# A change to a kernel

A Trainium2 kernel in Tile. Each change is traced through the code before it is run; then its result is given, and at the end why.

## The inputs

From the reference program:

~~~python
D_MODEL = 1024
BATCH = 1
SEQ = 256
DEPTH = 2
SSD_HEADS = 16
SSD_HEAD_DIM = 64
SSD_WIDTH = SSD_HEADS * SSD_HEAD_DIM
SSD_GROUPS = 4
SSD_STATE = 128
CONV_K = 4
SSD_CHUNK = 128
CONV_DIM = SSD_WIDTH + 2 * SSD_GROUPS * SSD_STATE
ATT_HEADS = 16
ATT_HEAD_DIM = 64
ATT_WIDTH = ATT_HEADS * ATT_HEAD_DIM
ATT_BRANCHES = ((128, 1), (512, 4), (2048, 16))
BAND_BLOCK = 128
MIX_WIDTH = SSD_WIDTH + ATT_WIDTH
IN_PROJ = SSD_WIDTH + CONV_DIM + SSD_HEADS + 3 * ATT_WIDTH
D_FF = 2816
EPS = 1e-6
DEPTH_2 = 1
CONV_DIM_2 = 512
CONV_WIDTH = 31
GLA_HEADS = 4
GLA_DK = 128
GLA_DV = 256
GLA_LOWRANK = 16
GLA_TAU = 16.0
GLA_CHUNK = 64
QK_DIM = GLA_HEADS * GLA_DK
V_DIM = GLA_HEADS * GLA_DV
N_BRANCH = 2
N_GROUPS = 4
EXPERTS_PER_GROUP = 8
N_EXPERTS = N_GROUPS * EXPERTS_PER_GROUP
TOP_K = 2
D_EXPERT = 512
N_MOD = 6
IN_SIZES = (2 * CONV_DIM_2, QK_DIM, QK_DIM, V_DIM, V_DIM, GLA_LOWRANK, N_BRANCH * D_MODEL)
_drawn_inputs = setup_inputs
def setup_inputs(seed=0):
    out = dict(first_inputs(seed))
    for name, value in second_inputs(seed + 1).items():
        if name != "x":
            out[name + "_2"] = value
    return out
def setup_inputs(seed=0):
    import zlib
    import numpy as np
    out = dict(_drawn_inputs(seed))
    spreads = {}
    factors = {'ffn1_norm': 3.5,
     'd_skip': 5.963,
     'ssd_norm': 3.205,
     'q_norm': 8.0,
     'k_norm': 8.0,
     'ffn2_norm': 5.293,
     'b_ada_2': 4.612,
     'g_norm1_2': 6.376,
     'b_dw_2': 64.0,
     'g_conv_ln_2': 64.0,
     'b_conv_ln_2': 200.0,
     'b_conv_pw_2': 157.92,
     'w_a2_2': 3.524,
     'b_a2_2': 34.582,
     'g_gla_norm_2': 8.0,
     'g_norm2_2': 5.044,
     'b_router_g_2': 22.965,
     'b_router_e_2': 80.078}
    for name, (base, spread) in spreads.items():
        noise = np.random.default_rng([zlib.crc32(name.encode()), seed]).standard_normal(out[name].shape)
        drawn = base * np.exp(spread * noise) if base else spread * noise
        out[name] = __import__('jax').numpy.asarray(drawn.astype(out[name].dtype))
    for name, factor in factors.items():
        out[name] = (out[name] * factor).astype(out[name].dtype)
    return out
~~~

## The kernel

This version passes the check below. Parts that the changes do not touch are left out, as marked.

~~~python
from contextlib import ExitStack
from itertools import chain
import concourse.bass as bass
import concourse.tile as tile
from concourse import mybir
from concourse.bass import ds
from concourse._compat import with_exitstack
F32 = mybir.dt.float32
F32R = mybir.dt.float32r
I32 = mybir.dt.int32
U8 = mybir.dt.uint8
AF = mybir.ActivationFunctionType
ALU = mybir.AluOpType
AX = mybir.AxisListType
PSUM = bass.MemoryType.PSUM
DRAM = bass.MemoryType.DRAM
P = 128
D = 1024
KD = D // P
DFF = 2816
KF = DFF // P
EPS = 1e-6
BIG = 1e30
NEXP = 32
RC = 0.375**0.2
CAP = 64
RAWB = 4
HLB = 3
# ... lines 29 to 31 left out
BATCH = 4
GR = 1
WK = 5
LAG = 2
def paced(gen, start, every):
    for _ in range(start):
        yield
    for _ in gen:
        for _ in range(every):
            yield
class Kern:
    def __init__(self, ctx, tc, a, out, dbg=None):
        self.ctx, self.tc, self.nc, self.a, self.out = ctx, tc, tc.nc, a, out
        self.dbg = dbg or {}
        self.uid = 0
        self.bg = []
        self.units = 0
        self.mod_n = 0
    def dump(self, name, ap):
        if name in self.dbg:
            self.nc.gpsimd.dma_start(self.dbg[name], ap)
    def nm(self, s):
        self.uid += 1
        return f"{s}_{self.uid}"
    def t(self, pool, shape, tag, dtype=F32, bufs=None):
        kw = {} if bufs is None else {"bufs": bufs}
        return pool.tile(shape, dtype, tag=tag, name=self.nm(tag), **kw)
    def rsqrt(self, src, n, scale, pool=None):
        nc, pool = self.nc, pool or self.small
        m = self.t(pool, [P, n], "nw_m")
        md = m.rearrange("p (a b) -> p a b", a=src.shape[1]) if len(src.shape) == 3 else m
        nc.vector.tensor_scalar(md, src, scale, EPS, op0=ALU.mult, op1=ALU.add)
        t = self.t(pool, [P, n], "nw_t")
        y = self.t(pool, [P, n], "nw_y", bufs=6)
# ... lines 66 to 77 left out
    def tick(self):
        for item in list(self.bg):
            for _ in range(item[1]):
                if next(item[0], self) is self:
                    self.bg.remove(item)
                    break
    def beside(self, gen, rate=1):
        item = (gen, rate)
        self.bg.append(item)
        return item
    def drain(self, item=None):
        for it in [item] if item else list(self.bg):
            for _ in it[0]:
                pass
            if it in self.bg:
                self.bg.remove(it)
    def load_row(self, pool, src, n, tag, bufs=None, queue=None):
        g = self.t(pool, [P, n], tag, bufs=bufs)
        (queue or self.nc.gpsimd).dma_start(g, src.to_broadcast([P, n]))
        return g
    def split(self, r, n, w):
        nc = self.nc
        pool, n_hl = self.hl_ring[self.units % len(self.hl_ring)]
        self.units += 1
        hi = self.t(pool, [P, 2, 512], "hi", F32R, bufs=n_hl)
        lo = self.t(pool, [P, 2, 512], "lo", F32R, bufs=n_hl)
        if n > 2:
            hi, lo = (
                x.rearrange("p a b -> p (a b)").rearrange("p (k n) -> p k n", n=w) for x in (hi, lo)
            )
        h, l = hi[:, :n, :w], lo[:, :n, :w]
        nc.scalar.activation(h, r, AF.Copy)
        nc.vector.tensor_tensor(l, r, h.bitcast(F32), op=ALU.subtract)
        return h, l
    def raw(self):
        pool, n_raw = self.raw_ring[self.nraw % len(self.raw_ring)]
        self.nraw += 1
        return self.t(pool, [P, 4, 512], "raw", bufs=n_raw)
    def rings(self, raws, hls):
        self.nraw, self.units = 0, 0
        self.raw_ring = [(p, n) for p, n in raws for _ in range(n)]
        self.hl_ring = [(p, n) for p, n in hls for _ in range(n)]
    def wstream(self, src, n0, w, k_lo=0, k_hi=None):
        nc = self.nc
        k_hi = k_hi or src.shape[0] // P
        view = src.rearrange("(k p) n -> p k n", p=P)
        kr = 2048 // w if w == 256 else 4
        for k0 in range(k_lo, k_hi, kr):
            kn = min(kr, k_hi - k0)
            raw = self.raw()
            if kr > 4:
                raw = raw.rearrange("p a b -> p (a b)").rearrange("p (k n) -> p k n", n=w)
            step = kr // 2 if self.nraw == 1 else kr
            for s0 in range(0, kn, step):
                s1 = min(s0 + step, kn)
                nc.sync.dma_start(raw[:, s0:s1, :w], view[:, k0 + s0 : k0 + s1, n0 : n0 + w])
            for s0 in range(0, kn, kr // 2):
                sn = min(kr // 2, kn - s0)
                hi, lo = self.split(raw[:, s0 : s0 + sn, :w], sn, w)
                for s in range(sn):
                    yield k0 + s0 + s, hi[:, s, :], lo[:, s, :]
                self.tick()
    def gemm_x(self, src, n0, w, xh, xl, k_lo=0, k_hi=None, ps=None):
        nc = self.nc
        kt = src.shape[0] // P
        ps = ps or [self.t(self.mm, [P, 512], "mm") for _ in range(2)]
        for kc, hi, lo in self.wstream(src, n0, w, k_lo, k_hi):
            for t in range(2):
                sl = slice(t * P, (t + 1) * P)
                nc.tensor.matmul(ps[t][:, :w], xh[:, kc, sl], hi, start=kc == 0, stop=False)
                nc.tensor.matmul(ps[t][:, :w], xh[:, kc, sl], lo, start=False, stop=False)
                nc.tensor.matmul(ps[t][:, :w], xl[:, kc, sl], hi, start=False, stop=kc == kt - 1)
        return ps
    def gemm_w(self, src, n0, w, xh, xl):
        nc = self.nc
        kt = src.shape[0] // P
        nch = w // P
        n = xh.shape[2]
        for c0 in range(0, nch, 2):
            ps = [self.t(self.mm, [P, 512], "mm") for _ in range(2)]
            for kc, hi, lo in self.wstream(src, n0 + c0 * P, 256):
                for c in range(2):
                    sl = slice(c * P, (c + 1) * P)
                    o = ps[c][:, :n]
                    nc.tensor.matmul(o, hi[:, sl], xh[:, kc, :], start=kc == 0, stop=False)
                    nc.tensor.matmul(o, hi[:, sl], xl[:, kc, :], start=False, stop=False)
                    nc.tensor.matmul(o, lo[:, sl], xh[:, kc, :], start=False, stop=kc == kt - 1)
            for c in range(2):
                yield c0 + c, ps[c][:, :n]
    def split_T(self, src, n, dst_h, dst_l, c0, t):
        nc = self.nc
        pt = self.t(self.tp, [P, 4, P], "tp")
        for j in range(n):
            nc.tensor.transpose(pt[:, j, :], src[:, j * P : (j + 1) * P], self.ident)
        h = dst_h[:, c0 : c0 + n, t * P : (t + 1) * P]
        l = dst_l[:, c0 : c0 + n, t * P : (t + 1) * P]
        nc.scalar.activation(h, pt[:, :n, :], AF.Copy)
        nc.vector.tensor_tensor(l, pt[:, :n, :], h.bitcast(F32), op=ALU.subtract)
    def prep_begin(self, gain_src, queue=None):
        if callable(gain_src):
            self.gain, self.dst, self.xgs = gain_src()
        else:
            self.gain = self.load_row(self.gpool, gain_src, D, "gain", queue=queue)
            self.dst, self.xgs = (self.xh, self.xl), None
        self.ss = self.t(self.small, [P, 2, 2], "ss", bufs=2)
    def prep_late(self, halves):
        for xg, t, nb in halves:
            self.split_T(xg, 4, *self.dst, nb * 4, t)
        yield
    def prep_half(self, t, nb, late=None):
        nc = self.nc
        sl = slice(nb * 512, (nb + 1) * 512)
        xg = self.t(self.tmp, [P, 512], "xg") if self.xgs is None else self.xgs[:, t, sl]
        nc.vector.tensor_mul(xg, self.x[:, t, sl], self.gain[:, sl])
        sq = self.t(self.tmp, [P, 512], "sq", bufs=1)
        nc.scalar.activation(sq, self.x[:, t, sl], AF.Square, accum_out=self.ss[:, t, nb : nb + 1])
        if late is None:
            self.split_T(xg, 4, *self.dst, nb * 4, t)
        else:
            late.append((xg, t, nb))
    def prep_end(self):
        nc = self.nc
        s = self.t(self.small, [P, 2], "ss2", bufs=2)
        nc.vector.tensor_add(s, self.ss[:, :, 0], self.ss[:, :, 1])
        self.rstd = self.rsqrt(s, 2, 1.0 / D)
    def residual(self, t, nb, ps, scale):
        sl = slice(nb * 512, (nb + 1) * 512)
        self.nc.vector.scalar_tensor_tensor(
            self.x[:, t, sl], ps, scale, self.x[:, t, sl], op0=ALU.mult, op1=ALU.add
        )
    def turn_h(self, hs, n, hh, hl, c0):
        for t in range(2):
            self.split_T(hs[t], n, hh, hl, c0, t)
            yield
    def ffn(self, wg, wu, wd, next_gain, background=None):
        nc = self.nc
        rstd = self.rstd
        with self.tc.tile_pool(name=self.nm("ffn"), bufs=1, reuse_waits="tile") as pool:
            hh = self.t(pool, [P, KF, 256], "hh", F32R)
            hl = self.t(pool, [P, KF, 256], "hl", F32R)
            for n0 in range(0, DFF, 512):
                w = min(512, DFF - n0)
                pg = self.gemm_x(wg, n0, w, self.xh, self.xl)
                sg = []
                for t in range(2):
                    s = self.t(pool, [P, 512], "sg", bufs=3)
                    nc.scalar.activation(s[:, :w], pg[t][:, :w], AF.Silu, scale=rstd[:, t : t + 1])
                    sg.append(s)
                pu = self.gemm_x(wu, n0, w, self.xh, self.xl)
                hs = []
                for t in range(2):
                    h = self.t(pool, [P, 512], "h", bufs=3)
                    hs.append(h)
                    nc.vector.scalar_tensor_tensor(
                        h[:, :w], pu[t][:, :w], rstd[:, t : t + 1], sg[t][:, :w],
                        op0=ALU.mult, op1=ALU.mult,
                    )
                self.beside(self.turn_h(hs, w // P, hh, hl, n0 // P))
                if background:
                    background(pool)
            if next_gain is not None:
                self.prep_begin(next_gain)
            late = []
            for nb in range(2):
                ps = self.gemm_x(wd, nb * 512, 512, hh, hl)
                for t in range(2):
                    self.residual(t, nb, ps[t], 0.5)
                    if next_gain is not None:
                        self.prep_half(t, nb, late if nb else None)
            if next_gain is not None:
                self.prep_end()
                self.beside(self.prep_late(late))
    def mixer(self, i, next_gain):
        nc, a = self.nc, self.a
        w_in = a["w_in"][i]
        rstd = self.rstd
        tc = self.tc
        with tc.tile_pool(name=self.nm("mix"), bufs=1, reuse_waits="tile") as pool:
            cw, dtb, alog, dsk, qg, kg = self.params
            nrmw = self.load_row(self.gpool, a["ssd_norm"][i : i + 1, :], D, "gain")
            rb = self.t(pool, [P, 256], "rb")
            rbs = self.beside(self.rms_row(pool, rstd, rb))
            xs = self.t(pool, [P, 2, D], "xs")
            BT = self.t(pool, [P, 4, 256], "BT")
            CT = self.t(pool, [P, 4, 256], "CT")
            Bk = self.t(pool, [P, 4, P], "Bk")
            dt = self.t(pool, [P, 2, 16], "dt")
            adt = self.t(pool, [P, 2, 16], "adt")
            for nb in range(4):
                pads = []
                for c, pc in self.gemm_w(w_in, D + nb * 512, 512, self.xh, self.xl):
                    if rbs:
                        self.drain(rbs)
                        rbs = None
                    pad = self.t(pool, [P, 272], "pad", bufs=5)
                    nc.gpsimd.memset(pad[:, 0:3], 0.0)
                    nc.vector.tensor_mul(pad[:, 3:259], pc, rb)
                    pads.append(pad)
                if nb == 0:
                    dts = self.beside(self.step_sizes(pool, w_in, rb, dt, adt, dtb, alog))
                conv = self.conv_steps(pool, nb, pads, cw, xs, BT, CT, Bk), 1
                if nb < 3:
                    self.bg.append(conv)
            cath = self.t(pool, [P, 16, 256], "cath", F32R)
            catl = self.t(pool, [P, 16, 256], "catl", F32R)
            self.drain(dts)
            scan = self.beside(chain(conv[0], self.ssd(pool, dt, adt, xs, BT, CT, Bk, dsk)))
            att = self.qkv(pool, w_in, rstd, qg, kg, 0)
            self.drain()
            self.beside(self.attend(pool, att, cath, catl, 0))
            ssg = self.z_gate(pool, w_in, rstd, xs)
            self.drain()
            self.beside(self.ssd_out(xs, ssg, nrmw, cath, catl))
            att = self.qkv(pool, w_in, rstd, qg, kg, 1)
            self.drain()
            self.beside(self.attend(pool, att, cath, catl, 1))
            self.prep_begin(next_gain)
            w_out = a["w_out"][i]
            ps = [[self.t(self.mm, [P, 512], "mm") for _ in range(2)] for _ in range(2)]
            for nb in range(2):
                self.gemm_x(w_out, nb * 512, 512, cath, catl, 0, 8, ps[nb])
            self.drain()
            late = []
            for nb in range(2):
                self.gemm_x(w_out, nb * 512, 512, cath, catl, 8, 16, ps[nb])
                for t in range(2):
                    self.residual(t, nb, ps[nb][t], 1.0)
                    self.prep_half(t, nb, late if nb else None)
            self.prep_end()
            self.beside(self.prep_late(late))
    def mixer_params(self, i):
        nc, a, dc = self.nc, self.a, self.dc
# ... lines 310 to 325 left out
        yield
    def rms_row(self, pool, rstd, rb):
        nc = self.nc
        yield
        rbp = self.t(self.tp, [P, 512], "tp")
        for t in range(2):
            dg = self.t(pool, [P, P], "dg", bufs=2)
            nc.vector.tensor_scalar(dg, self.ident, rstd[:, t : t + 1], None, op0=ALU.mult)
            nc.tensor.matmul(rbp[:, t * P : (t + 1) * P], self.ones, dg, start=True, stop=True)
        nc.scalar.activation(rb, rbp[:, :256], AF.Copy)
        yield
    def conv_steps(self, pool, nb, pads, cw, xs, BT, CT, Bk):
        nc = self.nc
        def turn(j, so):
            if j < 8:
                pt = self.t(self.tp, [P, 2, 256], "tp")
                for t in range(2):
                    nc.tensor.transpose(pt[:, t, :P], so[:, t * P : (t + 1) * P], self.ident)
                nc.scalar.activation(xs[:, :, j * P : (j + 1) * P], pt[:, :, :P], AF.Copy)
            elif j < 12:
                pt = self.t(self.tp, [P, 512], "tp")
                nc.tensor.transpose(pt[:, :P], so[:, 0:P], self.ident)
                nc.scalar.activation(Bk[:, j - 8, :], pt[:, :P], AF.Copy)
        done = []
        for c in range(4):
            j, pad = nb * 4 + c, pads[c]
            acc = self.t(pool, [P, 256], "s1", bufs=6)
            nc.scalar.activation(acc, pad[:, 0:256], AF.Copy, scale=cw[:, j : j + 1])
            for k in range(1, 4):
                tap = cw[:, k * 16 + j : k * 16 + j + 1]
# ... lines 356 to 362 left out
            else:
                so = CT[:, j - 12, :]
            nc.scalar.activation(so, acc, AF.Silu, bias=cw[:, 64 + j : 65 + j])
            done.append((j, so))
            if c >= 2:
                turn(*done.pop(0))
            yield
        for x in done:
            turn(*x)
            yield
    def step_sizes(self, pool, w_in, rb, dt, adt, dtb, alog):
        nc = self.nc
        w = self.t(pool, [P, 2 * KD, 16], "s1", bufs=6)[:, :KD, :]
# ... lines 376 to 381 left out
        nc.scalar.activation(wh, w, AF.Copy)
        nc.gpsimd.tensor_tensor(wl, w, wh.bitcast(F32), op=ALU.subtract)
        yield
        pd = self.t(self.ax, [P, 512], "ax")
        for kc in range(KD):
            o = pd[:16, :256]
            nc.tensor.matmul(o, wh[:, kc, :], self.xh[:, kc, :], start=kc == 0, stop=False)
            nc.tensor.matmul(o, wh[:, kc, :], self.xl[:, kc, :], start=False, stop=False)
            nc.tensor.matmul(o, wl[:, kc, :], self.xh[:, kc, :], start=False, stop=kc == KD - 1)
        dT = self.t(pool, [P, 256], "s1", bufs=6)[:16, :]
        nc.vector.tensor_mul(dT, pd[:16, :256], rb[:16, :])
        yield
        pt = self.t(self.ax, [P, 2, 256], "ax")
# ... lines 395 to 401 left out
        u = self.t(pool, [P, 2, 16], "dtu")
        nc.scalar.activation(u, ab, AF.Exp, scale=-1.0)
        yield
        l1 = self.log1p_small(pool, u)
# ... lines 406 to 425 left out
    def ssd(self, pool, dt, adt, xs, BT, CT, Bk, dsk):
# ... lines 427 to 438 left out
        def heads(x):
            return x.rearrange("p (h e) -> p h e", h=4)
        def bc(x, g):
            return x[:, g * 4 : g * 4 + 4].unsqueeze(2).to_broadcast([P, 4, 64])
# ... lines 443 to 461 left out
        def decays(g, c):
# ... lines 463 to 471 left out
            M = self.t(pool, [P, 4, P], "wk", bufs=WK)
            nc.scalar.activation(M, psg, AF.Exp)
            X = self.t(pool, [P, 320], "X", bufs=2)
# ... lines 475 to 479 left out
        def result(g, c):
            gs = slice(g * 256, (g + 1) * 256)
            cbm, prev = st[g]
            M, X = st[g, c]
# ... lines 484 to 497 left out
        for i in range(9):
# ... lines 499 to 504 left out
            yield
    def z_gate(self, pool, w_in, rstd, y):
        nc = self.nc
        ssg = self.t(self.small, [P, 2, 4], "ssg", bufs=2)
        for nb in range(2):
            pz = self.gemm_x(w_in, nb * 512, 512, self.xh, self.xl)
            for t in range(2):
                sl = slice(nb * 512, (nb + 1) * 512)
                z = self.t(pool, [P, 512], "q", bufs=3)
                nc.scalar.activation(z, pz[t], AF.Silu, scale=rstd[:, t : t + 1])
                nc.vector.tensor_mul(y[:, t, sl], y[:, t, sl], z)
                for g in range(2 * nb, 2 * nb + 2):
                    sq = self.t(self.tmp, [P, 512], "sq", bufs=1)
                    nc.scalar.activation(
                        sq[:, :256], y[:, t, g * 256 : (g + 1) * 256], AF.Square, accum_out=ssg[:, t, g : g + 1]
                    )
        return ssg
    def ssd_out(self, y, ssg, nrmw, cath, catl):
# ... lines 523 to 525 left out
        for t in range(2):
# ... lines 527 to 532 left out
            for nb in range(2):
                yield
                self.split_T(y[:, t, nb * 512 : (nb + 1) * 512], 4, cath, catl, nb * 4, t)
        self.dump("yssd", y)
    def qkv(self, pool, w_in, rstd, qg, kg, nb):
        nc = self.nc
        qT = self.t(pool, [P, 8, 256], "qT")
        kT = self.t(pool, [P, 4, 256], "kT")
        vz = self.t(pool, [P, 2, 8, P], "vz")
        halves = (slice(0, 64), slice(64, 128))
        for hh in range(2):
            nc.gpsimd.memset(qT[halves[1 - hh], hh::2, :], 0.0)
            nc.gpsimd.memset(vz[:, :, hh::2, halves[1 - hh]], 0.0)
        parts = [(qT, qg, 3088 + nb * 512, 0, 8, 0), (kT, kg, 4112 + nb * 512, 0, 8, 0)]
        for dst, gain, col, h0, nh, skip in parts:
            pq = self.gemm_x(w_in, col, 512, self.xh, self.xl)
            post = self.beside(self.qk_post(pool, pq, rstd, qT if dst is qT else None, kT, gain, h0, nh, skip))
            next(post[0])
        pv = self.gemm_x(w_in, 5136 + nb * 512, 512, self.xh, self.xl)
        for t in range(2):
            for hh, b in enumerate(halves):
                nc.scalar.activation(
                    vz[:, t, hh::2, b], pv[t].rearrange("p (h e) -> p h e", h=8)[:, hh::2, :],
                    AF.Copy, scale=rstd[:, t : t + 1],
                )
        return qT, kT, vz
    def qk_post(self, pool, pq, rstd, qT, kT, gain, h0, nh, skip):
        nc = self.nc
        w, n = nh * 64, nh // 2
        halves = (slice(0, 64), slice(64, 128))
        hs = self.t(self.small, [P, 2, 8], "hs", bufs=2)
        raws = []
        for t in range(2):
            q = self.t(pool, [P, 512], "q", bufs=3)
            nc.scalar.activation(q[:, :w], pq[t][:, skip : skip + w], AF.Copy, scale=rstd[:, t : t + 1])
            sq = self.t(self.tmp, [P, 512], "sq", bufs=1)
            nc.scalar.activation(sq[:, :w], q[:, :w], AF.Square)
            nc.vector.tensor_reduce(
                hs[:, t, :nh], sq[:, :w].rearrange("p (h e) -> p h e", h=nh), axis=AX.X, op=ALU.add
            )
            raws.append(q)
        yield
        rq = self.rsqrt(hs[:, :, :nh], 2 * nh, 1.0 / 64)
        for t in range(2):
            q3 = raws[t][:, :w].rearrange("p (h e) -> p h e", h=nh)
# ... lines 578 to 581 left out
        for t in range(2):
# ... lines 583 to 586 left out
            if qT is None:
                nc.scalar.activation(kT[:, h0 // 2 : h0 // 2 + n, ts], pt[:, :n, :], AF.Copy, scale=gain)
            else:
                for hh, b in enumerate(halves):
                    nc.scalar.activation(
                        qT[b, h0 + hh : h0 + 2 * n : 2, ts], pt[b, :n, :], AF.Copy, scale=gain[b, :]
                    )
            yield
    def attend(self, pool, att, cath, catl, nb):
# ... lines 596 to 599 left out
        def scores(h):
# ... lines 601 to 604 left out
            S = self.t(pool, [P, 4, P], "wk", bufs=WK).rearrange("p a b -> p (a b)")
            mx = self.t(self.small, [P, 2], "mx", bufs=4)
            for t, sl in tiles:
                nc.vector.tensor_tensor_reduce(
                    out=S[:, sl], in0=pS[:, sl], in1=self.amask[:, sl], scale=1.0, scalar=-3e38,
                    op0=ALU.add, op1=ALU.max, accum_out=mx[:, t : t + 1],
                )
# ... lines 612 to 621 left out
        def turned(h):
            S = st["S", h]
            pT = self.t(self.tp, [P, 4, P], "tp")
            for q in range(3):
                nc.tensor.transpose(pT[:, q, :], S[:, q * P : (q + 1) * P], self.ident)
            PT = self.t(pool, [P, 4, P], "wk", bufs=WK)
            nc.vector.tensor_copy(PT[:, :3, :], pT[:, :3, :])
            st["PT", h] = PT
        def values(h):
            hp, hh = divmod(h, 2)
            j = 8 + 4 * nb + hp
            PT = st["PT", h]
# ... lines 634 to 651 left out
    def mod_begin(self):
        nc, a = self.nc, self.a
        cc = self.t(self.tmp, [P, 512], "xg")[:, :KD]
        nc.sync.dma_start(cc, a["c_2"].rearrange("o (p k) -> (o p) k", p=P))
        self.cact = self.t(self.const, [P, KD], "cact")
        nc.scalar.activation(self.cact, cc, AF.Silu)
        self.modd = self.t(self.dram, [1, 8 * D], "modd")
    def mod_step(self, pool):
# ... lines 660 to 681 left out
        self.beside(self.mod_end(pool, acc, b, n, n0))
    def mod_end(self, pool, acc, b, n, n0):
        nc = self.nc
        br = self.t(pool, [1, 512], "mbias")
        nc.gpsimd.dma_start(br, b[0:1, n0 : n0 + 512])
        hi = self.t(pool, [P, 512], "mhi", F32R)
        lo = self.t(pool, [P, 512], "mlo", F32R)
        nc.scalar.activation(hi, acc, AF.Copy)
        nc.vector.tensor_tensor(lo, acc, hi.bitcast(F32), op=ALU.subtract)
# ... lines 691 to 693 left out
        nc.tensor.matmul(pm, self.onesr, hi, start=True, stop=False)
# ... lines 695 to 697 left out
    def mod_row(self, pool, idx, tag, bufs=None):
        return self.load_row(pool, self.modd[0:1, idx * D : (idx + 1) * D], D, tag, bufs)
    def mod_gain(self, pool, idx, gain_src, tag):
        s = self.mod_row(pool, idx, tag, bufs=2)
        g = self.load_row(pool, gain_src, D, tag, bufs=2)
        self.nc.vector.scalar_tensor_tensor(s, s, 1.0, g, op0=ALU.add, op1=ALU.mult)
        return s
    def mixer2_begin(self, ctx):
        nc, a = self.nc, self.a
        keep = self.keep = ctx.enter_context(self.tc.tile_pool(name="mix2", bufs=1, reuse_waits="tile"))
# ... lines 708 to 710 left out
        def make():
            gain = self.mod_gain(self.gpool, 1, a["g_norm1_2"], "gain")
            sh = self.t(keep, [KD, P], "shr")
            nc.gpsimd.dma_start(sh, self.modd[0:1, 0:D].rearrange("o (k p) -> (o k) p", p=P))
            pt = self.t(self.tp, [P, 512], "tp")
            nc.tensor.transpose(pt[:, :KD], sh, self.ident[:KD, :KD])
            sT = pt[:, :KD].unsqueeze(2).to_broadcast([P, KD, 2])
            h = self.oh[:, :, 256:258]
            nc.scalar.activation(h, sT, AF.Copy)
            nc.vector.tensor_tensor(self.ol[:, :, 256:258], sT, h.bitcast(F32), op=ALU.subtract)
            return gain, (self.oh, self.ol), sr
        return make
    def norm1(self):
        nc = self.nc
        sh1 = self.mod_row(self.gpool, 0, "gain")
        for nb in range(2):
            for t in range(2):
                sl = slice(nb * 512, (nb + 1) * 512)
                u = self.t(self.tmp, [P, 512], "xg")
                nc.vector.scalar_tensor_tensor(
                    u, self.xgs[:, t, sl], self.rstd[:, t : t + 1], sh1[:, sl], op0=ALU.mult, op1=ALU.add
                )
                self.split_T(u, 4, self.xh, self.xl, nb * 4, t)
                yield
    def mixer2(self):
        nc, a, tc = self.nc, self.a, self.tc
        w_in = a["w_in_2"][0]
        with ExitStack() as outer:
# ... lines 739 to 743 left out
            keep2 = gates.enter_context(tc.tile_pool(name="mix2a", bufs=1, reuse_waits="tile"))
            pool = inner.enter_context(tc.tile_pool(name="mix2b", bufs=1, reuse_waits="tile"))
            cl = self.t(keep2, [P, 4, 256], "cl", F32R)
            gt = self.t(keep2, [P, 2, D], "gt")
            V = self.t(keep2, [P, 2, D], "V")
# ... lines 749 to 801 left out
            A = []
# ... lines 803 to 893 left out
    def router_load(self, pool):
        nc, a = self.nc, self.a
        w = self.t(self.s2, [P, 324], "wr")
        self.wr = w[:, :288].rearrange("p (k n) -> p k n", n=36)
        self.rbias = w[:, 288:324]
        nc.gpsimd.dma_start(self.wr[:, :, 0:4], a["w_router_g_2"][0].rearrange("(k p) n -> p k n", p=P))
        nc.gpsimd.dma_start(self.wr[:, :, 4:36], a["w_router_e_2"][0].rearrange("(k p) n -> p k n", p=P))
        nc.gpsimd.dma_start(self.rbias[:, 0:4], a["b_router_g_2"].to_broadcast([P, 4]))
        nc.gpsimd.dma_start(self.rbias[:, 4:36], a["b_router_e_2"].to_broadcast([P, 32]))
    def router_begin(self, pool):
        nc = self.nc
        G = self.t(pool, [P, 2, D], "sr")
# ... lines 906 to 935 left out
        nc.scalar.activation(e1, e1, AF.Exp, scale=-1.0)
# ... lines 937 to 939 left out
    def gla_scores(self, pool, qT, kT, g, out):
# ... lines 941 to 944 left out
        S = self.t(pool, [P, 4, 256], "gS")
        nc.gpsimd.memset(S, 0.0)
        Pf = g
        def place(lhs, rhs, lvl):
            for t in range(2):
                sl = slice(t * P, (t + 1) * P)
                pa = self.t(self.ax, [P, 4, P], "ax")
                for h in range(4):
                    nc.tensor.matmul(pa[:, h, :], lhs[:, h, sl], rhs[:, h, sl], start=True, stop=True)
                nc.vector.copy_predicated(
                    Ad[:, t], self.gmask[:, lvl : lvl + 1, :].to_broadcast([P, 4, P]), pa
                )
# ... lines 957 to 960 left out
        while s <= 128:
            def half(x, u):
                return x.rearrange("p h (m two s) -> p (h m) two s", two=2, s=s)[:, :, u, :]
            X = self.t(pool, [P, 4, 256], "gX", bufs=2)
# ... lines 965 to 1079 left out
    def route(self, pool, lows):
# ... lines 1081 to 1083 left out
        def scratch(j):
            return sc[:, j, :].rearrange("p (t e) -> p t e", t=2)
        def first_max(x, n, tag, cmp, e):
            m = self.t(pool, [P, 2], tag + "m")
            nc.vector.tensor_reduce(m, x, axis=AX.X, op=ALU.max)
            nc.vector.tensor_tensor(e, x, m.unsqueeze(2).to_broadcast([P, 2, n]), op=ALU.is_lt)
            i = self.iota[:, :n][:, None, :].to_broadcast([P, 2, n])
            nc.vector.scalar_tensor_tensor(e, e, 1000.0, i, op0=ALU.mult, op1=ALU.add)
            f = self.t(pool, [P, 2], tag + "f")
            nc.vector.tensor_reduce(f, e, axis=AX.X, op=ALU.min)
            nc.vector.tensor_tensor(e, i, f.unsqueeze(2).to_broadcast([P, 2, n]), op=cmp)
            return m, e
# ... lines 1096 to 1120 left out
        wg = self.t(pool, [P, 2], "rwg")
        nc.vector.tensor_reduce(wg, ex, axis=AX.X, op=ALU.add)
# ... lines 1123 to 1126 left out
        nc.vector.scalar_tensor_tensor(dn, e2, 1.0, wg, op0=ALU.add, op1=ALU.mult)
# ... lines 1128 to 1145 left out
        nc.scalar.activation(ch[:, :, :, 0], comb, AF.Copy)
        nc.vector.tensor_tensor(ch[:, :, :, 1], comb, ch[:, :, :, 0].bitcast(F32), op=ALU.subtract)
        yield comb, ch, cnt
    def moe_begin(self):
        nc = self.nc
        self.s2 = self.moe.enter_context(
            self.tc.tile_pool(name="stream2", bufs=1, side="right", reuse_waits="tile")
        )
        self.xg = self.t(self.s2, [P, 2, D], "T")
        self.sh2 = self.t(self.const, [P, KD], "cact")
        nc.gpsimd.dma_start(self.sh2, self.modd[0:1, 3 * D : 4 * D].rearrange("o (p k) -> (o p) k", p=P))
        self.loads = self.expert_loads()
        self.loaded = []
        self.eraws, self.neraw = [], 0
        self.prefetch(self.s2, RAW2)
    def prefetch(self, pool, n):
        self.eraws += [(pool, n)] * n
        self.refill(n)
    def eraw(self):
        pool, n = self.eraws[self.neraw % len(self.eraws)]
        self.neraw += 1
        return self.t(pool, [P, 4, 512], "raw", bufs=n)
    def refill(self, n):
        self.loaded += [x for _, x in zip(range(n), self.loads)]
    def moe_more(self):
        s3 = self.moe.enter_context(
            self.tc.tile_pool(name="stream3", bufs=1, side="right", reuse_waits="tile")
        )
        self.prefetch(s3, RAW3)
    def moe_final(self):
        nc, a, tc = self.nc, self.a, self.tc
        with ExitStack() as ctx:
            lp = ctx.enter_context(tc.tile_pool(name="moe", bufs=1, reuse_waits="tile"))
            self.mm = ctx.enter_context(tc.tile_pool(name="moe_mm", bufs=2, space=PSUM, reuse_waits="tile"))
            self.tp = ctx.enter_context(tc.tile_pool(name="moe_tp", bufs=2, space=PSUM, reuse_waits="tile"))
            accp = ctx.enter_context(tc.tile_pool(name="moe_acc", bufs=1, space=PSUM, reuse_waits="tile"))
# ... lines 1182 to 1193 left out
    def norm2(self, u2h, u2l):
        nc = self.nc
        def low(h, u, l, r):
            return lambda: nc.vector.scalar_tensor_tensor(
                l, u, r, h.bitcast(F32), op0=ALU.mult, op1=ALU.subtract
            )
        lows = []
        for k0 in range(0, KD, 4):
            for t in range(2):
# ... lines 1203 to 1205 left out
                u = self.xg[:, t, :].rearrange("p (q k) -> p k q", k=KD)[:, k0 : k0 + 4, :]
                r = self.rstd[:, t : t + 1]
                nc.scalar.activation(h, u, AF.Copy, scale=r)
                lows.append(low(h, u, l, r))
        return lows
    def finish_rows(self):
        nc, a = self.nc, self.a
        rows = []
        for _ in range(2):
            w = self.eraw().rearrange("p a b -> p (a b)").rearrange("p (k n) -> p k n", n=D)
            rows += [w[:, 0, :], w[:, 1, :]]
        Gf, shf, g, _ = rows
        for dst, idx in ((Gf, 7), (shf, 6)):
            nc.sync.dma_start(dst, self.modd[0:1, idx * D : (idx + 1) * D].to_broadcast([P, D]))
        nc.sync.dma_start(g, a["g_final_2"].rearrange("(o n) -> o n", o=1).to_broadcast([P, D]))
        nc.vector.scalar_tensor_tensor(Gf, Gf, 1.0, g, op0=ALU.add, op1=ALU.mult)
        return Gf, shf
    def finish(self, pool, acc, rows, cnt, comb):
        big = self.nc.values_load(cnt[0:1, 0:1], min_val=0, max_val=256)
        h = self.t(pool, [P, 2, D], "u2h")
        z = self.t(pool, [P, 2, D], "u2l")
        self.last_norm(acc, h, z, rows)
        with self.tc.If(big > CAP):
            self.overflow(pool, comb, h, z)
            self.last_norm(None, h, z, rows)
    def last_norm(self, acc, h, z, rows):
        nc = self.nc
        Gf, shf = rows
        ss = self.t(self.small, [P, 2, 2], "ss", bufs=2)
        parts = [(t, nb, slice(nb * 512, (nb + 1) * 512)) for t in range(2) for nb in range(2)]
        for t, nb, sl in parts:
# ... lines 1237 to 1242 left out
            nc.scalar.activation(z[:, t, sl], y, AF.Square, accum_out=ss[:, t, nb : nb + 1])
        s2 = self.t(self.small, [P, 2], "ss2", bufs=2)
        nc.vector.tensor_add(s2, ss[:, :, 0], ss[:, :, 1])
        rstd = self.rsqrt(s2, 2, 1.0 / D)
        for t, nb, sl in parts:
            nc.vector.tensor_mul(h[:, t, sl], h[:, t, sl], Gf[:, sl])
        for t, nb, sl in parts:
            nc.vector.scalar_tensor_tensor(
                z[:, t, sl], h[:, t, sl], rstd[:, t : t + 1], shf[:, sl], op0=ALU.mult, op1=ALU.add
            )
            nc.sync.dma_start(self.out[0, t * P : (t + 1) * P, sl], z[:, t, sl])
    def expert_loads(self):
        a = self.a
        def of(nmk, e, k):
            for i in range(2):
                for s in range(2):
                    src = a[nmk][0, e + s].rearrange("(p k) n -> p k n", k=k)
                    raw = self.eraw()
                    self.nc.sync.dma_start(
                        raw.rearrange("p a b -> p (a b)").rearrange("p (k n) -> p k n", k=k // 2),
                        src[:, i * k // 2 : (i + 1) * k // 2, :],
                    )
                    yield raw
# ... lines 1266 to 1271 left out
    def halves(self, hooks=()):
        for i in range(2):
            yield i, (self.loaded.pop(0), self.loaded.pop(0))
            self.refill(2)
            for f in hooks[i] if hooks else ():
                f()
    def gather(self, pool, b, u2h, u2l, pos, out, banks=None, lows=()):
# ... lines 1279 to 1290 left out
        T = self.t(self.s2 if b % 2 else pool, [P, KD, BATCH, CAP], "T")
        out += [sel, T]
        n_k = len(banks) if banks else 1
        for k0 in range(0, KD, n_k):
            pgs = banks or [self.t(self.tp, [P, 512], "tp")]
            pgs = [x[:, : BATCH * CAP].rearrange("p (e s) -> p e s", e=BATCH) for x in pgs]
            for n, src in enumerate((u2h, u2l)):
                for kc, pg in enumerate(pgs, k0):
                    sl = slice(kc * P, (kc + 1) * P)
                    for t in range(2):
                        nc.tensor.matmul(
                            pg, src[:, t, sl], sel[:, t], start=n == 0 and t == 0, stop=n == 1 and t == 1
                        )
            for kc, pg in enumerate(pgs, k0):
                sh = self.sh2[:, kc : kc + 1]
                if kc % 2:
                    nc.vector.tensor_scalar(T[:, kc], pg, sh, None, op0=ALU.add)
                else:
                    self.filled = nc.scalar.activation(T[:, kc], pg, AF.Identity, bias=sh).ins
            yield
    def slots(self, pool, sel, ei, e, combs, out):
# ... lines 1312 to 1322 left out
        nc.scalar.activation(selT, pt[:, :256], AF.Copy)
        ws = self.t(self.small, [P, 1], "wsl", bufs=4)
        for s in range(2):
            q = slice(s * CAP, (s + 1) * CAP)
# ... lines 1327 to 1329 left out
    def project(self, pool, x, copy, *hooks):
        nc = self.nc
        pg = self.t(self.mm, [P, 512], "mm")
        for i, raws in self.halves(hooks):
            for k in range(4):
                kc = 4 * i + k
                for s, w in enumerate(raws):
                    nc.tensor.matmul(
                        pg[s * CAP : (s + 1) * CAP, :], x[:, kc, s, :], w[:, k, :],
                        start=kc == 0, stop=kc == KD - 1,
                    )
        s = self.t(pool, [P, 512], "gu", bufs=4)
        copy(s, pg)
        return s.rearrange("p (q k) -> p k q", k=4)
    def hidden(self, pool, gu, out):
        nc = self.nc
        for j in range(2):
# ... lines 1347 to 1349 left out
            if j == 0:
                H = self.t(pool, [P, 4, P], "H", bufs=2)
                nc.scalar.activation(H, pt, AF.Silu)
            else:
                nc.vector.tensor_mul(H, H, pt)
                out.append(H)
            yield
    def down(self, pool, e, H, selT, ws, acc, *hooks):
# ... lines 1358 to 1371 left out
        for nb in range(2):
# ... lines 1373 to 1378 left out
            nc.scalar.activation(yh, y, AF.Copy)
            nc.vector.tensor_tensor(yl, y, yh.bitcast(F32), op=ALU.subtract)
            ys.append((yh, yl))
        def spread():
            for t, nb in ((0, 0), (0, 1), (1, 0), (1, 1)):
                for n, y in enumerate(ys[nb]):
                    nc.tensor.matmul(
                        acc[t][nb], selT[:, t * P : (t + 1) * P], y,
                        start=e == 0 and n == 0, stop=e == NEXP - 2 and n == 1,
                    )
        return spread
    def experts(self, pool, u2h, u2l, lows, route, pos, acc):
        nc = self.nc
        def on_scalar(d, s):
            nc.scalar.activation(d, s, AF.Copy)
        def some(gen, n):
            return lambda: [next(gen, None) for _ in range(n)]
        def none():
            pass
        batch, last, spread = [], None, none
        gat = self.gather(pool, 0, u2h, u2l, pos, batch, acc[0] + acc[1], lows)
        for e in range(0, NEXP, 2):
# ... lines 1401 to 1411 left out
            filled = self.filled
            gu.append(self.project(pool, x, on_scalar, [spread], [some(gat, 2 if ei else 3)]))
            if e == 0:
                with self.tc.issue_after(filled):
                    comb, combs, cnt = next(route)
            slots = self.slots(pool, sel, ei, e, combs, so)
            gu.append(
                self.project(pool, x, nc.vector.tensor_copy, [some(turns, 1), some(slots, 1)], [])
            )
# ... lines 1421 to 1431 left out
    def overflow(self, pool, comb, y, z):
# ... lines 1433 to 1439 left out
        for t in range(2):
            nc.vector.scalar_tensor_tensor(
                u, self.x[:, t, :], self.rstd[:, t : t + 1], G2, op0=ALU.mult, op1=ALU.mult
            )
            for k in range(KD):
# ... lines 1445 to 1449 left out
        nc.vector.memset(y, 0.0)
        with tc.For_i(0, NEXP, 1) as e:
            def rows(nmk, k):
                return a[nmk][0, ds(e, 1)].rearrange("o (p k) n -> p (o k) n", k=k)
            hid = self.t(pool, [P, KD, 256], "T")
            ws = {}
            for nmk in ("w1_2", "w3_2"):
                v = rows(nmk, KD)
                for i in range(2):
                    raw = self.raw()
                    nc.sync.dma_start(raw, v[:, 4 * i : 4 * i + 4, :])
                    ws[nmk, i] = raw
            for c in range(4):
                pp = []
                for nmk in ("w1_2", "w3_2"):
                    pg = self.t(self.mm, [P, 512], "mm")
                    for kc in range(KD):
                        w = ws[nmk, kc // 4][:, kc % 4, :].rearrange("p (q k) -> p k q", k=4)[:, c, :]
                        nc.tensor.matmul(pg[:, :256], w, u2T[:, kc, :], start=kc == 0, stop=kc == KD - 1)
                    pp.append(pg)
                nc.scalar.activation(hid[:, c, :], pp[0][:, :256], AF.Silu)
                nc.vector.tensor_mul(hid[:, c, :], hid[:, c, :], pp[1][:, :256])
            v = rows("w2_2", 4)
            w2 = []
            for i in range(2):
                raw = self.raw()
                r = raw.rearrange("p a b -> p (a b)").rearrange("p (k n) -> p k n", n=D)
                nc.sync.dma_start(r, v[:, 2 * i : 2 * i + 2, :])
                w2.append(r)
            cc = self.t(self.small, [P, 2, 2], "ss", bufs=2)[:, :, 0:1]
            nc.vector.tensor_copy(cc, comb[:, :, ds(e, 1)])
            for t in range(2):
                for nb in range(2):
                    sl = slice(nb * 512, (nb + 1) * 512)
                    pg = self.t(self.mm, [P, 512], "mm")
                    for c in range(4):
                        nc.tensor.matmul(
                            pg, hid[:, c, t * P : (t + 1) * P], w2[c // 2][:, c % 2, sl],
                            start=c == 0, stop=c == 3,
                        )
                    nc.vector.scalar_tensor_tensor(
                        y[:, t, sl], pg, cc[:, t, :], y[:, t, sl], op0=ALU.mult, op1=ALU.add
                    )
    def load_constants(self, sq, dc):
        nc, a = self.nc, self.a
        nc.sync.dma_start(sq[:, 1:4, :], a["const_sq"][1:4].rearrange("m p q -> p m q"))
        misc = self.t(self.const, [P, 168], "cmisc")
        nc.sync.dma_start(misc[:, :160], a["const_misc"])
        self.iota, self.iota2 = misc[:, 0:32], misc[:, 32:160]
        self.identr = self.t(self.const, [P, P], "identr", F32R)
        self.tri_gtr = self.t(dc, [P, P], "tri_gtr", F32R)
        self.onesr = self.t(dc, [P, P], "onesr", F32R)
        self.amask = self.t(dc, [P, 384], "amask")
        nc.sync.dma_start(self.amask, a["const_amask"])
        self.gmask = self.t(dc, [P, 8, P], "gmask", U8)
        gm = self.t(self.gpool, [P, D], "gain")
        nc.sync.dma_start(gm, a["const_gmask"].rearrange("p a b -> p (a b)"))
        yield
        nc.gpsimd.tensor_copy(self.identr, self.ident)
        nc.gpsimd.tensor_copy(self.tri_gtr, self.tri_gt)
        nc.gpsimd.tensor_copy(self.onesr, self.ones)
        nc.gpsimd.tensor_copy(self.gmask.rearrange("p a b -> p (a b)"), gm)
    def run(self, parts=("l0", "l1", "b2", "moe")):
        nc, a, tc, ctx = self.nc, self.a, self.tc, self.ctx
        self.const = ctx.enter_context(tc.tile_pool(reuse_waits="tile", name="const", bufs=1))
        self.dram = ctx.enter_context(tc.tile_pool(name="scratch", bufs=1, space=DRAM))
        self.small = ctx.enter_context(tc.tile_pool(reuse_waits="tile", name="small", bufs=4))
        self.stream = ctx.enter_context(tc.tile_pool(reuse_waits="tile", name="stream", bufs=1))
        sq = self.t(self.const, [P, 4, P], "csq")
        self.ident, self.tri_le, self.tri_gt, self.ones = (sq[:, j, :] for j in range(4))
        self.x = self.t(self.const, [P, 2, D], "x")
        nc.sync.dma_start(sq[:, 0, :], a["const_sq"][0])
        self.moe = ctx.enter_context(ExitStack())
        dense = ExitStack()
        with dense:
            hlp = dense.enter_context(tc.tile_pool(reuse_waits="tile", name="split", bufs=1))
            self.rings([(self.stream, RAWB)], [(hlp, HLB)])
            self.dc = dc = dense.enter_context(tc.tile_pool(reuse_waits="tile", name="dense", bufs=1))
            self.gpool = dense.enter_context(tc.tile_pool(reuse_waits="tile", name="gains", bufs=2))
            self.tmp = dense.enter_context(tc.tile_pool(reuse_waits="tile", name="tmp", bufs=2))
            xp = dense.enter_context(tc.tile_pool(name="xT", bufs=1))
            self.mm = dense.enter_context(tc.tile_pool(reuse_waits="tile", name="mm", bufs=4, space=PSUM))
            self.tp = dense.enter_context(tc.tile_pool(reuse_waits="tile", name="tp", bufs=2, space=PSUM))
            self.ax = dense.enter_context(tc.tile_pool(reuse_waits="tile", name="ax", bufs=2, space=PSUM))
            self.xh = self.t(xp, [P, KD, 256], "xh", F32R)
            self.xl = self.t(xp, [P, KD, 256], "xl", F32R)
            self.prep_begin(a["ffn1_norm"][0:1, :], nc.scalar)
            for t in range(2):
                for nb in range(2):
                    sl = slice(nb * 512, (nb + 1) * 512)
                    nc.sync.dma_start(self.x[:, t, sl], a["x"][0, t * P : (t + 1) * P, sl])
                    self.prep_half(t, nb)
            self.prep_end()
            consts = []
            def later(pool):
                if not consts:
                    consts.append(self.load_constants(sq, dc))
                    next(consts[0])
                    self.mod_begin()
                else:
                    next(consts[0], None)
                    self.mod_step(pool)
            for i in range(2):
                if f"l{i}" not in parts:
                    continue
                params = self.mixer_params(i)
                def before_mixer(pool):
                    later(pool)
                    if self.mod_n:
                        with tc.issue_after(self.mod_last):
                            next(params, None)
                self.ffn(a["ffn1_w_gate"][i], a["ffn1_w_up"][i], a["ffn1_w_down"][i],
                         a["mix_norm"][i : i + 1, :], before_mixer)
                self.dump(f"x{i}a", self.x)
                self.mixer(i, a["ffn2_norm"][i : i + 1, :])
                self.dump(f"x{i}b", self.x)
                nxt = a["ffn1_norm"][1:2, :]
                if i and "b2" in parts:
                    nxt = self.mixer2_begin(dense)
                self.ffn(a["ffn2_w_gate"][i], a["ffn2_w_up"][i], a["ffn2_w_down"][i], nxt, later)
                self.dump(f"x{i}c", self.x)
            if "b2" in parts:
                self.mixer2()
        if "moe" in parts:
            self.moe_final()
        else:
            for t in range(2):
                nc.sync.dma_start(self.out[0, t * P : (t + 1) * P, :], self.x[:, t, :])
@with_exitstack
def tile_model(ctx: ExitStack, tc: tile.TileContext, a, out, **kw):
    parts = kw.pop("parts", ("l0", "l1", "b2", "moe"))
    Kern(ctx, tc, a, out, **kw).run(parts)
def constants():
    import numpy as np
    f = np.float32
    i = np.arange(P)
    r, c = i[:, None], i[None, :]
    sq = np.stack([r == c, r <= c, r > c, np.ones((P, P), bool)]).astype(f)
    q = np.concatenate([np.full(128, 0), np.full(256, 128)])[None, :] + r
    k = np.concatenate([np.arange(128), np.arange(256)])[None, :]
    def count(dist):
        return (
            ((dist >= 0) & (dist <= 128)).astype(f)
            + ((dist >= 0) & (dist % 4 == 0)).astype(f)
            + ((dist >= 0) & (dist % 16 == 0)).astype(f)
        )
# ... lines 1596 to 1598 left out
    for b in range(7):
        s = 1 << b
        lv.append((r // (2 * s) == c // (2 * s)) & ((r // s) % 2 == 0) & ((c // s) % 2 == 1))
    lv.append(r == c)
    gmask = np.ascontiguousarray(np.stack(lv, 1).astype(f))
    misc = np.zeros((P, 160), f)
    misc[:, 0:32] = np.arange(32)
    misc[:, 32:160] = np.arange(128) % CAP + 1
    return {"const_sq": sq, "const_amask": amask, "const_gmask": gmask, "const_misc": misc}
_INS = [
    "x", "ffn1_norm", "ffn1_w_gate", "ffn1_w_up", "ffn1_w_down", "mix_norm", "w_in", "conv_w", "conv_b",
# ... lines 1610 to 1615 left out
def kernel(**inputs):
# ... lines 1617 to 1625 left out
    for name, v in every.items():
        v = _np.ascontiguousarray(v)
        arrays[f"in_{name}_dram"] = v
        args[name] = nc.dram_tensor(
            f"in_{name}_dram", v.shape, _mybir.dt.from_np(v.dtype), kind="ExternalInput"
        ).ap()
    out = nc.dram_tensor(
# ... lines 1633 to 1639 left out
~~~

## The check

Each version is built for the chip and then run in the instruction-level simulator with its race detector on. The run must end, and the outputs must be finite and agree with the reference within bounds. A version can fail by a data race, a semaphore race, a deadlock, NaN or inf, wrong values, a read of memory that it has not written, or a refusal by the build. The simulator fills memory that was never written with NaN and refuses most reads of bytes that still belong to an earlier tile. Tile gives a tile its slot at its first write; tiles of one tag take their slots in the order in which the code first writes them, while other ready work may be reordered; a deadlock over slots is found when the kernel is built.

## Change 1, to the kernel above

~~~diff
--- before.py
+++ after.py
@@ -205,35 +205,33 @@
         self.nc.vector.scalar_tensor_tensor(
             self.x[:, t, sl], ps, scale, self.x[:, t, sl], op0=ALU.mult, op1=ALU.add
         )
-    def turn_h(self, hs, n, hh, hl, c0):
-        for t in range(2):
-            self.split_T(hs[t], n, hh, hl, c0, t)
-            yield
     def ffn(self, wg, wu, wd, next_gain, background=None):
         nc = self.nc
         rstd = self.rstd
         with self.tc.tile_pool(name=self.nm("ffn"), bufs=1, reuse_waits="tile") as pool:
             hh = self.t(pool, [P, KF, 256], "hh", F32R)
             hl = self.t(pool, [P, KF, 256], "hl", F32R)
-            for n0 in range(0, DFF, 512):
-                w = min(512, DFF - n0)
-                pg = self.gemm_x(wg, n0, w, self.xh, self.xl)
-                sg = []
-                for t in range(2):
-                    s = self.t(pool, [P, 512], "sg", bufs=3)
-                    nc.scalar.activation(s[:, :w], pg[t][:, :w], AF.Silu, scale=rstd[:, t : t + 1])
-                    sg.append(s)
-                pu = self.gemm_x(wu, n0, w, self.xh, self.xl)
-                hs = []
-                for t in range(2):
-                    h = self.t(pool, [P, 512], "h", bufs=3)
-                    hs.append(h)
-                    nc.vector.scalar_tensor_tensor(
-                        h[:, :w], pu[t][:, :w], rstd[:, t : t + 1], sg[t][:, :w],
-                        op0=ALU.mult, op1=ALU.mult,
-                    )
-                self.beside(self.turn_h(hs, w // P, hh, hl, n0 // P))
-                if background:
+            rb = self.t(pool, [P, 256], "rb")
+            rbs = self.beside(self.rms_row(pool, rstd, rb))
+            half = self.t(self.small, [P, 2], "halfr", bufs=1)
+            nc.vector.tensor_scalar(half, rstd, 0.5, None, op0=ALU.mult)
+            for n0 in range(0, DFF, 256):
+                gates = []
+                for c, pg in self.gemm_w(wg, n0, 256, self.xh, self.xl):
+                    if rbs:
+                        self.drain(rbs)
+                        rbs = None
+                    g = self.t(pool, [P, 256], "g", bufs=4)
+                    nc.vector.tensor_mul(g, pg, rb)
+                    nc.scalar.activation(g, g, AF.Silu)
+                    gates.append(g)
+                for c, pu in self.gemm_w(wu, n0, 256, self.xh, self.xl):
+                    h = self.t(pool, [P, 256], "h", bufs=4)
+                    nc.vector.tensor_mul(h, pu, gates[c])
+                    hi = hh[:, n0 // P + c, :]
+                    nc.scalar.activation(hi, h, AF.Copy)
+                    nc.vector.tensor_tensor(hl[:, n0 // P + c, :], h, hi.bitcast(F32), op=ALU.subtract)
+                if background and n0 % 512 == 0:
                     background(pool)
             if next_gain is not None:
                 self.prep_begin(next_gain)
@@ -241,7 +239,7 @@
             for nb in range(2):
                 ps = self.gemm_x(wd, nb * 512, 512, hh, hl)
                 for t in range(2):
-                    self.residual(t, nb, ps[t], 0.5)
+                    self.residual(t, nb, ps[t], half[:, t : t + 1])
                     if next_gain is not None:
                         self.prep_half(t, nb, late if nb else None)
             if next_gain is not None:
@@ -1492,7 +1490,6 @@
                     )
     def load_constants(self, sq, dc):
         nc, a = self.nc, self.a
-        nc.sync.dma_start(sq[:, 1:4, :], a["const_sq"][1:4].rearrange("m p q -> p m q"))
         misc = self.t(self.const, [P, 168], "cmisc")
         nc.sync.dma_start(misc[:, :160], a["const_misc"])
         self.iota, self.iota2 = misc[:, 0:32], misc[:, 32:160]
@@ -1540,6 +1537,7 @@
                     nc.sync.dma_start(self.x[:, t, sl], a["x"][0, t * P : (t + 1) * P, sl])
                     self.prep_half(t, nb)
             self.prep_end()
+            nc.scalar.dma_start(sq[:, 1:4, :], a["const_sq"][1:4].rearrange("m p q -> p m q"))
             consts = []
             def later(pool):
                 if not consts:
~~~

### Trace

1. The hunks in order.
 - `turn_h` is deleted.
 - The `ffn` body: tags `sg` and `h` (3 x [P,512]) are replaced by `rb` [P,256], `dg` 2 x [P,128] (from `rms_row`), `g` 4 x [P,256] and `h` 4 x [P,256]. `halfr` [P,2] is added in `self.small`. `gemm_x` becomes `gemm_w` in blocks of 256, so PSUM `mm` tiles hold features by tokens. `hh`/`hl` are written directly. `background` is gated by `n0 % 512 == 0`.
 - `residual` gets `half[:, t : t + 1]` instead of 0.5.
 - `load_constants` loses the DMA into `sq[:, 1:4, :]`.
 - `run` gains that DMA on `nc.scalar`, after the first `prep_end`.

2. `turn_h` removal. Its only printed caller was `self.beside(self.turn_h(...))`, also removed. It carried the transposes of `h` into `hh`/`hl`. The replacement writers are `nc.scalar.activation(hi, h, AF.Copy)` and the subtract into `hl[:, n0 // P + c, :]`, so nothing is left to transpose if `gemm_w` gives the transposed product.

3. Orientation. `nc.tensor.matmul(o, hi[:, sl], xh[:, kc, :], ...)` has the 128 weight columns stationary and 256 tokens moving. By the Trainium skill's TensorE page the result is lhsT.T @ rhs, so `o` is [128 features, 256 tokens], the layout of one `hh[:, k, :]`. The output is 256 fp32, 1 KiB of a 2 KiB bank. The two `mm` tiles are separate, with one accumulation group each: start at kc 0, stop at kc 7.

4. Indices. 2816 / 256 = 11 blocks. At n0 = 0, `nch` = 2, so c0 = 0 only and c = 0, 1 write chunks 0 and 1. At n0 = 1280, chunks 10 and 11. At n0 = 2560, chunks 20 and 21, the last of KF = 22. `gates[c]` has two entries when c reaches 1. All 22 chunks are written for all 256 tokens before `gemm_x(wd, ...)` reads them as `xh[:, kc, sl]`.

5. Does the 256-wide stream read `xh` before `prep_late` has written chunks 4..7? In `wstream`, kr = 2048 // 256 = 8, so the first split covers kc 0..3, and `self.tick()` follows them. `prep_late` was put into `bg` at the end of the preceding stage and does all its splits before its one yield. That first tick therefore traces chunks 4..7 ahead of the matmuls of kc 4..7. Chunks 0..3 come from nb = 0, split at once. The question closes on that tick. In the very first `ffn` nothing is late.

6. Is `rb` written before it is read? `rms_row` yields first, so tick one only starts it and tick two, at the end of the first stream, runs its body. Then `gemm_w` yields c = 0 and `self.drain(rbs)` finishes the generator before `nc.vector.tensor_mul(g, pg, rb)`. Had a tick exhausted and removed it, draining would be a no-op. The tuple `rbs` is truthy and set to None once. Closed.

7. `rms_row` values. `dg` is ident times rstd per partition; `self.ones` transposed times `dg` puts rstd[token j] on every partition in column j. The two token halves fill columns 0..127 and 128..255 of one bank, each a single start/stop matmul. The second start clears bits but not data, as the PSUM page of the Trainium skill says, so the first half survives for the ACT copy into `rb`.

8. Who writes `self.ones` before the first `ffn`? It is `sq[:, 3, :]`. The old load ran only inside the first `later` call, too late for the new read. The moved `nc.scalar.dma_start(sq[:, 1:4, :], ...)` is traced before any `ffn`, so the read has a recorded writer for Tile's semaphore. It touches columns 1..3 only, while pending transposes read `sq[:, 0, :]`: disjoint bytes. Its ACT queue is a plain HWDGE copy. `tri_gt` and `tri_le` are covered by the same transfer, earlier than before.

9. The mathematics. Old: h = silu(rstd·g)·rstd·u, then x += 0.5·down. New: h = silu(rstd·g)·u and x += (0.5·rstd)·down. In the down product tokens are partitions, so `half[:, t : t + 1]` is the token's own factor. Equal up to rounding; the split of h into hi and lo has relative error, so the missing factor costs no accuracy. Nothing overflows fp32 at such magnitudes.

10. Lifetime of `half`. It is written once per `ffn` from `rstd`, before `prep_end` replaces `self.rstd`. With bufs=1, the second `ffn`'s write waits for the first's residual reads, all VectorE work already traced. No cycle.

11. Operand legality. `tensor_mul(g, pg, rb)` and `tensor_mul(h, pu, gates[c])` have one PSUM and one SBUF input; the subtract has two SBUF inputs starting at partition 0, the same quadrant. `residual` takes `ps` in PSUM, an SBUF pointer scalar and `x`. Only ACT and DVE touch PSUM besides PE. `activation(g, g, AF.Silu)` is in place with equal patterns.

12. Slots. Per block two `g` and two `h` are taken from 4 each; two `mm` tiles per gemm from 4, each freed by its `tensor_mul`. `rbp` takes one of two `tp` slots and is freed by the copy; its matmuls need only `ones`, `ident` and `rstd`. No holder waits on a later tile of its own tag.

13. Background count. Old n0 = 0, 512, ..., 2560: 6 calls. New: multiples of 512 up to 2560, also 6, so `mod_step` and `mixer_params` advance as often. Ticks between calls: old 2 gemms x 4 = 8; new 4 gemms x 2 = 8. The last interval has 8 where it had 6 (2 from the 512 block's end aside), and the down projection still follows.

14. Correction to step 13: from the call at 2048 to the call at 2560 the old code had 4 ticks (two gemms of two) and the new has 8. More progress, not less. `mod_step`'s own lines are partly left out; its calls and pool are unchanged.

15. Space. Old `sg` + `h` were 12 KiB; new is 1 + 1 + 4 + 4 = 10 KiB, so the ffn pool shrinks. `halfr` adds some 32 bytes to `small` for the whole kernel; the totals of other phases cannot be formed.

16. Weighing. No step left a fault. The riskiest new access is the read of `self.ones` in the first `rms_row`, closed by the DMA on `nc.scalar` ahead of the first `ffn`; next is `xh` chunks 4..7, closed by the tick. What remains is the small permanent growth in `small` and unseen lines. The forecast is a pass.

Verdict before the run: it passes the check (chance of passing: 90 in 100).

### Result

The version passed the check.

## Why change 1 passed

A near version read memory that it had not written, or went out of bounds:

~~~text
RuntimeError: Attempt to read data for sbuf tensor csq_1_66 (id: 6) accessed memory that's uninitialized
~~~

From that version to this one:

~~~diff
--- before.py
+++ after.py
@@ -1491,5 +1491,4 @@
     def load_constants(self, sq, dc):
         nc, a = self.nc, self.a
-        nc.sync.dma_start(sq[:, 1:4, :], a["const_sq"][1:4].rearrange("m p q -> p m q"))
         misc = self.t(self.const, [P, 168], "cmisc")
         nc.sync.dma_start(misc[:, :160], a["const_misc"])
@@ -1539,4 +1538,5 @@
                     self.prep_half(t, nb)
             self.prep_end()
+            nc.scalar.dma_start(sq[:, 1:4, :], a["const_sq"][1:4].rearrange("m p q -> p m q"))
             consts = []
             def later(pool):
~~~

The place most exposed is the new `rms_row` call in `ffn`. It runs `nc.tensor.matmul(rbp[:, t * P : (t + 1) * P], self.ones, dg, start=True, stop=True)`, and `self.ones` is `sq[:, 3, :]` of the tile tagged `csq`. The first `ffn` reaches that matmul at the second tick of its first `gemm_w`, within block n0 = 0.

In the near version, columns 1 to 3 of `sq` were loaded only in `load_constants`, which `later` first steps from `background(pool)` after that block. The read came first in program order, so no earlier write existed for it to depend on. The message names `csq_1_66` as uninitialized. It names no instruction, so `ones` is the likely reader; `ident`, column 0, had been loaded earlier in `run`.

The passing version issues `nc.scalar.dma_start(sq[:, 1:4, :], ...)` in `run` after the first `self.prep_end()` and before any `ffn`. Tile then has a writer to order the matmul after. The rule comes from the check, which refuses reads of unwritten memory, and from the order of these code lines.

The rest of the change holds too: `gemm_w` gives features by tokens, and `rstd` left out of `h` returns through `half`.

On a chip. No chip run of this version is shown, and a pass in the simulator leaves that open.

The trace in hindsight. The forecast was right. Step 8 decided it: it found the new early read of `self.ones` and the DMA that now precedes it, which is what the near version's message confirms.

Step 13 is false in "The last interval has 8 where it had 6": the old block at 2560 has w = 256, so two streams of 2 ticks give 4. Step 14 gives that value.

The remark on background progress leans on `mod_step`, partly left out, and step 15 could not total the space of other phases. The pass settles that the build found room and that the changed pacing broke nothing in the simulator.

To carry over. When a change calls an existing helper earlier in a kernel, list the constants the helper reads and check that each one's load is traced before the new first call, since Tile can only order a read after a write already in the program.
